# A change to a kernel

A Trainium2 kernel in raw Bass. Each change is traced through the code before it is run; then its result is given, and at the end why.

## The inputs

From the reference program:

~~~python
D_MODEL = 2048
BATCH = 1
SEQ = 256
DEPTH = 1
CTX_LEN = 256
GRID_W = 64
ATTN_HEADS = 8
ATTN_HEAD_DIM = 64
ATTN_VALUE_DIM = 2 * ATTN_HEAD_DIM
ATTN_WIDTH = ATTN_HEADS * ATTN_VALUE_DIM
QK_WIDTH = 2 * ATTN_HEADS * ATTN_HEAD_DIM
ROPE_THETA = 10000.0
Q_BLOCK = 128
POOL_WINDOWS = (2, 4, 8, 16)
POOL_GROUPS = len(POOL_WINDOWS)
POOL_WIDTH = D_MODEL // 2
POOL_GROUP_DIM = POOL_WIDTH // POOL_GROUPS
N_BRANCHES = 2
D_FF = 4 * D_MODEL
EPS = 1e-6
Q_OFF = 0
K_OFF = Q_OFF + QK_WIDTH
V_OFF = K_OFF + QK_WIDTH
P_OFF = V_OFF + ATTN_WIDTH
G_OFF = P_OFF + POOL_WIDTH
IN_WIDTH = G_OFF + N_BRANCHES * D_MODEL
DEPTH_2 = 2
N_MIXERS = 3
HEAD_DIM = 64
ROPE_DIM = HEAD_DIM // 4
ROPE_THETA_2 = 500000.0
NORM_EPS = 1e-5
A_HEADS = D_MODEL // HEAD_DIM
A_KV_HEADS = A_HEADS // 8
A_GROUP = A_HEADS // A_KV_HEADS
A_WIDTH = A_HEADS * HEAD_DIM
A_KV_WIDTH = A_KV_HEADS * HEAD_DIM
A_IN = 2 * A_WIDTH + 2 * A_KV_WIDTH
A_WINDOW = 128
A_QBLOCK = 128
B_HEADS = D_MODEL // HEAD_DIM
def setup_inputs(seed=0):
    out = dict(first_inputs(seed))
    for name, value in second_inputs(seed + 1).items():
        if name != "x":
            out[name + "_2"] = value
    return out
def setup_inputs(seed=0):
    import zlib
    import numpy as np
    out = dict(_drawn_inputs(seed))
    spreads = {}
    factors = {'q_norm_w': 4.414,
     'k_norm_w': 3.638,
     'lambda_q1': 8.0,
     'lambda_q2': 3.935,
     'norm_w_2': 8.0,
     'final_norm_w_2': 2.784,
     'a_sinks_2': 8.0,
     'b_cmp_k_pos_2': 8.0,
     'b_cmp_k_w1_2': 3.632,
     'b_cmp_k_w2_2': 3.637,
     'b_cmp_v_pos_2': 6.603}
    for name, (base, spread) in spreads.items():
        noise = np.random.default_rng([zlib.crc32(name.encode()), seed]).standard_normal(out[name].shape)
        drawn = base * np.exp(spread * noise) if base else spread * noise
        out[name] = __import__('jax').numpy.asarray(drawn.astype(out[name].dtype))
    for name, factor in factors.items():
        out[name] = (out[name] * factor).astype(out[name].dtype)
    return out
~~~

## The kernel

This version passes the check below. Parts that the changes do not touch are left out, as marked.

~~~python
from contextlib import ExitStack
import concourse.bass as bass
import concourse.mybir as mybir
import numpy as np
F32, F32R, I32 = mybir.dt.float32, mybir.dt.float32r, mybir.dt.int32
ACT = mybir.ActivationFunctionType
ALU = mybir.AluOpType
AX = mybir.AxisListType
P = 128
D = 2048
KT = D // P
NW = 512
UK = 4
L = 256
T = L // P
HEADS1, VD = 8, 128
W1 = 1024
EPS1, EPS2 = 1e-6, 1e-5
LAM_INIT = 0.8 - 0.6
HD = 64
KVG = 4
HG = 8
NC = 15
NEG = -1.0e30
B_GATES = 96
# ... lines 26 to 29 left out
UNIT, GROUP = {}, {}
UNITS = _g = 0
for _name, _nu, _ng in PHASES:
    UNIT[_name], GROUP[_name] = UNITS, _g
    UNITS, _g = UNITS + _nu, _g + _ng
BUILDS = [("ctx", 8), ("x", 8), ("heads", 4), ("pool", 4), ("mix", 8), ("mlp", 8), ("hidden", 32),
          ("a", 8), ("a_o", 8), ("b", 8), ("b_o", 8)]
BUILD = {}
_b = 0
for _name, _nb in BUILDS:
    BUILD[_name] = _b
    _b += _nb
RMS = {"rows": 0, "att1": 4, "mlp": 28, "a": 29, "b": 30, "final": 31}
ROUND_A, ROUND_B = 0, 8
FILLS = {"a_z": ((1, 1, 2), (2, 0, 0, 2), (1, 1, 1, 1), (1, 1, 1, 1)),
         "b_z": ((1, 1, 1), (0, 0, 0, 1)) + 6 * ((1, 1, 0, 0),)}
GATES_BEFORE = {"a_z": 0, "b_z": KVG}
SMALL = 19
# ... lines 48 to 53 stand in the diff
    return before, sum(tiles[:n + 1]) // 2 - before
def plus(base, step, i):
    return base if i is None else base + step * i
def dit_kernel(nc, a, out):
    ctx = ExitStack()
    sb = lambda n, s, d=F32: ctx.enter_context(nc.sbuf_tensor(n, s, d))
    sem = lambda n: ctx.enter_context(nc.semaphore(n))
    v3 = lambda ap, n: ap.rearrange("p (t n) -> p t n", n=n)
    raw = sb("raw", [P, 4, UK, NW])
    whi = sb("whi", [P, 2, UK, NW], F32R)
    wlo = sb("wlo", [P, 2, UK, NW], F32R)
    xhi = sb("xhi", [P, KT, L], F32R)
# ... lines 66 to 68 left out
    qkv = sb("qkv", [P, 10240])
# ... lines 70 to 72 left out
    ident = sb("ident", [P, P])
    cols1 = sb("cols1", [P, P])
    cols2 = sb("cols2", [P, V_END])
# ... lines 76 to 85 left out
    gate_b = sb("gate_b", [P, T, B_GATES])
    cmpk = sb("cmpk", [HD, KVG * NC])
# ... lines 88 to 122 left out
    q2, z2 = v3(big[:, 0:4096], D), v3(big[:, 4096:8192], D)
    kv_a = v3(qkv[:, 0:1024], NW)
    kv6 = v3(qkv[:, 0:3072], 1536)
    qs = v3(qkv[:, 3072:4096], NW)
    qT = qkv[0:HD, 4096:6144].rearrange("p (h t n) -> p h t n", h=HG, t=T)
    sm = v3(qkv[:, 6144:8192], L)
    pT = v3(qkv[:, 8192:9216], NW)
    kTs = qkv[0:HD, 9216:10240]
    kTw = z2[0:HD, 0, 0:1024]
    kdup = z2[:, 0, 1024:2048].rearrange("p (t g n) -> p t g n", t=T, g=KVG)
    kcT = z2[:, 1, 0:1024]
    cmpv = z2[0:NC, 1, 0:256]
    cmpk_g, cmpv_g = cols1[0:HD, 0:NC], modcol[0:NC, :]
    v_g = z2[:, 1, 256:512].rearrange("p (w t n) -> p w t n", w=2, t=T)
    blkT = z2[:, 1, 1024:1984].rearrange("p (l g c) -> p l g c", l=16, g=KVG)
    w1c = v3(rows, 256)
# ... lines 139 to 145 stand in the diff
    sm2 = v3(qkv[:, 1024:3072], L)
    sm_a = [[x[:, h, :] for h in range(HG)] for x in (sm, sm2)]
    sm3 = v3(z2[:, 0, 1024:2048], L), v3(z2[:, 1, 1024:2048], L)
    sm_b = [sm_a[0], [sm3[h // 4][:, h % 4, :] for h in range(HG)]]
    otmp = z2[:, 1, 512:1024]
    fin_w = big[:, 0:2048]
    acc = ctx.enter_context(nc.psum_tensor("acc", [P, 4, NW], F32))
    turn = ctx.enter_context(nc.psum_tensor("turn", [P, 2, NW], F32))
    aux = ctx.enter_context(nc.psum_tensor("aux", [P, 2, NW], F32))
    aux_flat = aux[:, :, :].rearrange("p b n -> p (b n)")
    turn_flat = turn[:, :, :].rearrange("p b n -> p (b n)")
    raw_in = [sem(f"raw_in{i}") for i in range(4)]
    hi_ready, lo_ready = sem("hi_ready"), sem("lo_ready")
    units_used = sem("units_used")
    acc_freed = sem("acc_freed")
    turned = sem("turned")
    hi_rounded, xt_ready = sem("hi_rounded"), sem("xt_ready")
# ... lines 163 to 178 left out
    masks_in, roped, kT_turned, kT_ready = sem("masks_in"), sem("roped"), sem("kT_turned"), sem("kT_ready")
# ... lines 180 to 183 left out
    cmp_w_in, dup_ready, cmp_turned, cmp_copied, blk_ready, hid_ready = (sem(n) for n in (
        "cmp_w_in", "dup_ready", "cmp_turned", "cmp_copied", "blk_ready", "hid_ready"))
    gelu_x, gelu_arg, gelu_tanh, gelu_done, hT_turned, hT_ready, cmp_out, cmp_stored = (sem(n) for n in (
# ... lines 187 to 191 left out
    def chained(eng, signal):
        count = [0, 0]
        def link(ins, i=None):
            count[0] += 1
            ins.then_inc(signal, 1)
            eng.wait_ge(signal, plus(count[0], count[1], i))
        def looped(per, turns):
            count[1] = per
            start = count[0]
            def end():
                assert count[0] - start == per, (count[0] - start, per)
                count[0], count[1] = start + per * turns, 0
            return end
# ... lines 205 to 207 left out
    def _(sp):
# ... lines 209 to 212 left out
        def column_blocks(name, w, first, blocks, c0=0, k_units=4, skip=0):
            with sp.Fori(0, blocks) as j:
                for k in range(k_units):
                    load(UNIT[name] + first + k, w[k * 512:(k + 1) * 512, bass.ds(c0 + j * NW, NW)], j, k_units)
# ... lines 217 to 229 left out
        for half, c0 in ((0, 2 * D), (1, 5 * D)):
            with sp.Fori(0, 2) as j:
                for k in range(4):
# ... lines 233 to 235 left out
                    for n in range(2):
                        m = 2 * k + n
                        load(u + 1 + n, a["w_mod"][(m % 4) * 512:(m % 4 + 1) * 512,
                                                   bass.ds(c0 + j * W1 + (m // 4) * NW, NW)], j, 12)
        column_blocks("wo", a["w_o"], 0, 4)
        with sp.Fori(0, 8) as e:
            for n in range(2):
                for k in range(4):
                    load(UNIT["mlp"] + 4 * n + k,
                         a["w_ff1"][k * 512:(k + 1) * 512, bass.ds(e * W1 + n * NW, NW)], e, 16)
            for n in range(4):
                for k in range(2):
                    load(UNIT["mlp"] + 8 + 2 * n + k,
                         a["w_ff2"][bass.ds(e * W1 + k * 512, 512), n * NW:(n + 1) * NW], e, 16)
# ... lines 250 to 256 stand in the diff
        sp.dma_start(out.rearrange("(t p) n -> p t n", p=P), rows3).then_inc(out_sent, 16)
        sp.wait_ge(out_sent, 16)
    @block.gpsimd
    def _(pool):
        pool.memset(neghalf[:, :], -0.5).then_inc(half_set, 1)
        pool.dma_start(rows3, a["ctx"].rearrange("(t p) n -> p t n", p=P)).then_inc(rows_in, 16)
        pool.dma_start(res3, a["x"].rearrange("(t p) n -> p t n", p=P)).then_inc(rows_in, 16)
        small = [
# ... lines 265 to 282 left out
        def root(n, width, i=None, per=0):
            pool.wait_ge(mean_ready, plus(n + 1, per, i))
            pool.tensor_tensor(rstd[:, 0:width], mean[:, 0:width], neghalf[:, 0:width], ALU.pow).then_inc(rstd_ready, 1)
        with pool.Fori(0, 4) as i:
            root(RMS["rows"], 1, i, 1)
        pool.wait_ge(turned, BUILD["x"])
# ... lines 289 to 298 left out
        pool.dma_start(ga_b, a["b_mod"][2 * D:3 * D].partition_broadcast(P)).then_inc(bias_in, 16)
        pool.dma_start(gm_b, a["b_mod"][5 * D:6 * D].partition_broadcast(P)).then_inc(bias_in, 16)
        pool.dma_start(tab[:, 0:672], a["c_masks"]).then_inc(masks_in, 16)
        pool.wait_ge(acc_freed, GROUP["wo"])
# ... lines 303 to 305 left out
        def queries(n, g):
            apart(pool, q_turned, 1 + plus(4 * n, 4, g), pool_passed)
            pool.tensor_copy(qs, q2[:, :, bass.ds(g * NW, NW)]).then_inc(qs_ready, 1)
        pool.wait_ge(roped, 1)
        with pool.Fori(0, KVG) as g:
            queries(0, g)
            apart(pool, out2, 2 + plus(4 * ROUND_A, 8, g), pool_passed)
            pool.tensor_copy(v_g[:, 0], kv_a[:, :, bass.ds(256 + g * HD, HD)]).then_inc(values_ready, 1)
        root(RMS["b"], 2)
        pool.wait_ge(turned, BUILD["b"] + 8)
        for n, (w1, w2) in enumerate((("kw1", "kw2"), ("vw1", "vw2"))):
            if n:
                pool.wait_ge(hid_ready, n)
            else:
# ... lines 320 to 326 stand in the diff
            apart(pool, out2, 2 + plus(4 * ROUND_B, 24, g), pool_passed)
            pool.tensor_copy(cmpk_g, cmpk[:, bass.ds(g * NC, NC)])
            pool.tensor_copy(cmpv_g, cmpv[:, bass.ds(g * HD, HD)])
            for n, v0 in enumerate((768, 1280)):
                ins = pool.tensor_copy(v_g[:, n], kv6[:, :, bass.ds(v0 + g * HD, HD)])
            ins.then_inc(values_ready, 1)
        pool.wait_ge(gated, 2 * KVG)
        pool.dma_start(fin_w, a["final_norm_w"].partition_broadcast(P)).then_inc(fin_in, 16)
        root(RMS["final"], 2)
    @block.scalar
    def _(act):
        for signal in (head_sq, exp1):
            act.sem_inc(signal, 1)
        link, looped = chained(act, act_chain)
        def split_halves(first, n, i=None, per=0):
            for k, half in ((h // 2, h % 2) for h in range(first, first + n)):
                if k < UNITS:
                    if half == 0:
                        act.wait_ge(raw_in[k % 4], plus(16 * (k // 4 + 1), 4 * per, i))
                    if k >= 2:
                        act.wait_ge(units_used, plus(2 * k - 3 + half, 2 * per, i))
                    on = slice(half * UK // 2, (half + 1) * UK // 2)
                    act.activation(whi[:, k % 2, on], raw[:, k % 4, on], ACT.Copy).then_inc(hi_ready, 1)
        def split(u, n, i=None, per=0):
            split_halves(2 * u, 2 * n, i, per)
# ... lines 352 to 354 left out
        def group_done(last, i=None, per=0):
            act.wait_ge(units_used, plus(2 * last + 2, 2 * per, i))
        def banks(g):
            return acc[:, 2 * (g % 2):2 * (g % 2) + 2, :]
        def build(g, k, dst, scale=None, shift=None, i=None, per=0):
# ... lines 360 to 362 left out
            if scale is None:
                act.activation(out2, bank, ACT.Copy).then_inc(hi_rounded, 1)
# ... lines 365 to 368 left out
            else:
                if g % 8 >= 2:
                    act.wait_ge(xt_ready, g - 1)
# ... lines 372 to 375 left out
                act.activation(out2, mtmp[:, g % 2, :], ACT.Copy).then_inc(hi_rounded, 1)
        act.dma_start(ident[:, :], a["c_ident"]).then_inc(c_in, 16)
# ... lines 378 to 381 left out
        act.activation(cols1[:, :], aux[:, 0, 0:P], ACT.Copy).then_inc(cols_ready, 1)
# ... lines 383 to 385 left out
        u0 = UNIT["mod1"]
        act.wait_ge(rows_in, 32)
        with act.Fori(0, 4) as i:
            act.activation(junk, arena[:, bass.ds(i * D, D)], ACT.Square, accum_out=lam[:, 6:7]).then_inc(sumsq_ready, 1)
            for n in range(2):
# ... lines 391 to 394 left out
                act.activation(modrow1[0:4, n, :], acc[0:4, 2 * n, :], ACT.Copy).then_inc(acc_freed, 1)
        act.wait_ge(setup_turned, 2)
        act.activation(cols2[:, :], aux[:, 0, 0:V_END], ACT.Copy).then_inc(cols_ready, 1)
# ... lines 398 to 405 left out
        u0 = UNIT["ctx"]
        with act.Fori(0, 2) as i:
            for n in range(2):
                split(u0 + 4 * n + 2, 4, i, 8)
                group_done(u0 + 4 * n + 3, i, 8)
                act.activation(kv_out[:, i, 2:4, n * NW:(n + 1) * NW], banks(n), ACT.Copy).then_inc(acc_freed, 1)
        for g in range(8):
            build(BUILD["x"] + g, 2 * g, xhi, lambda k: scale_x[:, k:k + 1], lambda k: shift_x[:, k:k + 1])
        u0 = UNIT["in"]
        dst = [qk6[:, 0:2, :], qk6[:, 2:4, :], v1[:, 0:2, :], u_rows]
        for g in range(8):
            split(u0 + 4 * g + 2, 4)
            group_done(u0 + 4 * g + 3)
            if g == 6:
                act.wait_ge(turned, BUILD["heads"])
            act.activation(dst[g // 2][:, :, (g % 2) * NW:(g % 2 + 1) * NW], banks(g), ACT.Copy).then_inc(acc_freed, 1)
# ... lines 422 to 425 left out
        u0, g0 = UNIT["att"], GROUP["att"]
        with act.Fori(0, HEADS1) as h:
            act.wait_ge(slab_turned, 1 + (h + 1))
            act.activation(slabT, aux_flat[:, 0:768], ACT.Copy).then_inc(slabT_ready, 1)
# ... lines 430 to 435 left out
            def copy_probs(t):
                act.wait_ge(attn_turned, plus(t + 1, T, h))
                act.activation(probT, aux[:, 0, :], ACT.Copy).then_inc(attnT_ready, 1)
            def copy_output(t):
                act.wait_ge(head_out, plus(t + 1, T, h))
                act.activation(orow[:, t, :], aux[:, 1, 0:VD], ACT.Copy).then_inc(head_sq, 1)
# ... lines 442 to 451 left out
            act.activation(gates[:, :, bass.ds(h * NW, NW)], banks(0), ACT.Tanh, scale=0.5).then_inc(acc_freed, 1)
            act.wait_ge(modcol_ready, 1 + plus(4, 1, h))
            group_done(u0 + 7, h, 8)
            act.activation(modrow2[0:4, :], acc[0:4, 2, :], ACT.Copy).then_inc(modrow_ready, 1)
# ... lines 456 to 461 left out
        u0 = UNIT["up"]
        with act.Fori(0, 4) as i:
            split(u0 + 2, 6, i, 12)
            for n in range(2):
# ... lines 466 to 468 left out
                act.activation(modrow3[0:4, n, :], turn[0:4, n, :], ACT.Copy).then_inc(modrow_ready, 1)
# ... lines 470 to 476 left out
        u0 = UNIT["mlp"]
        with act.Fori(0, 8) as e:
            for n in range(2):
                split(u0 + 4 * n + 2, 4, e, 16)
                group_done(u0 + 4 * n + 3, e, 16)
                act.activation(hid[:, :, n * NW:(n + 1) * NW], banks(n), ACT.Relu).then_inc(acc_freed, 1)
# ... lines 483 to 488 left out
        u0 = UNIT["a_in"]
        with act.Fori(0, 2) as i:
            for n in range(2):
                split(u0 + 4 * n + 2, 4, i, 8)
                group_done(u0 + 4 * n + 3, i, 8)
                act.activation(q2[:, :, bass.ds(i * W1 + n * NW, NW)], banks(n), ACT.Copy, scale=HD ** -0.5)\
                   .then_inc(acc_freed, 1)
        split_halves(2 * (u0 + 18), 8)
        group_done(u0 + 16 + 3)
        act.activation(kv_a, banks(0), ACT.Copy).then_inc(acc_freed, 1)
        def turn_keys(n, dst):
            act.wait_ge(kT_turned, n + 1)
            act.activation(dst, turn_flat[0:HD, :], ACT.Copy).then_inc(kT_ready, 1)
# ... lines 502 to 517 left out
        def copy_probs(r, g, per, p, keys):
# ... lines 519 to 521 left out
            act.activation(pT[0:n, p % 2, 0:w], turn[0:n, p % 2, 0:w], ACT.Copy).then_inc(probsT_ready[0], 1)
        def rounds(r0, keys, g, sm, name, sink=False):
# ... lines 524 to 531 left out
        def gate(u0, g):
            apart(act, units_used, plus(2 * u0 + 8, 8, g), act_passed)
            act.activation(q2[:, :, bass.ds(g * NW, NW)], banks(1), ACT.Tanh, scale=0.5).then_inc(gate_ready, 1)
        turn_keys(0, kTs)
        with act.Fori(0, KVG) as g:
            queries(0, g, "a_z")
            rounds(ROUND_A, KEYS_A, g, sm_a, "a_z", sink=True)
            gate(UNIT["a_z"], g)
        for g in range(8):
            build(BUILD["a_o"] + g, 2 * g, xhi, lambda k: 0.5)
        with act.Fori(0, 4) as i:
            split(UNIT["a_out"] + 2, 4, i, 4)
# ... lines 544 to 578 stand in the diff
            gate(UNIT["b_z"], g)
        for g in range(8):
            build(BUILD["b_o"] + g, 2 * g, xhi, lambda k: 0.5)
        with act.Fori(0, 3) as i:
            split(UNIT["b_out"] + 2, 4, i, 4)
        split(UNIT["b_out"] + 14, 2)
    @block.vector
    def _(dve):
        for signal, n in ((modcol_taken, 1), (masked2, 4), (out2_taken, 2)):
            dve.sem_inc(signal, n)
        link, looped = chained(dve, dve_chain)
        bc = lambda ap, shape: ap.to_broadcast(shape)
        def split_halves(first, n, i=None, per=0):
            for k, half in ((h // 2, h % 2) for h in range(first, first + n)):
                if k < UNITS:
                    on = slice(half * UK // 2, (half + 1) * UK // 2)
                    dve.wait_ge(hi_ready, plus(2 * k + 1 + half, 2 * per, i))
                    dve.tensor_tensor(wlo[:, k % 2, on], raw[:, k % 4, on], whi[:, k % 2, on].bitcast(F32), ALU.subtract)\
                       .then_inc(lo_ready, 1)
        def split(u, n, i=None, per=0):
            split_halves(2 * u, 2 * n, i, per)
# ... lines 600 to 602 left out
        def group_done(last, i=None, per=0):
            dve.wait_ge(units_used, plus(2 * last + 2, 2 * per, i))
        def banks(g):
            return acc[:, 2 * (g % 2):2 * (g % 2) + 2, :]
        def build(g, k, hi, lo, scale=None, shift=False, i=None, per=0):
# ... lines 608 to 610 left out
            if shift:
                dve.tensor_tensor(flat(lo), mtmp[:, g % 2, :], flat(hi).bitcast(F32), ALU.subtract).then_inc(xt_ready, 1)
            elif scale is None:
                dve.tensor_tensor(flat(lo), bank, flat(hi).bitcast(F32), ALU.subtract).then_inc(xt_ready, 1)
            else:
# ... lines 616 to 618 left out
                ins.then_inc(xt_ready, 1)
# ... lines 620 to 624 left out
        def rms_rows(n, eps, dst, src, width):
# ... lines 626 to 629 left out
            dve.tensor_scalar(mean[:, 0:T], mean[:, 0:T], 1.0 / width, eps, ALU.mult, ALU.add).then_inc(mean_ready, 1)
# ... lines 631 to 637 left out
        u0 = UNIT["mod1"]
        with dve.Fori(0, 4) as i:
            end = looped(0, 4)
            split(u0 + 2, 4, i, 8)
            dve.wait_ge(sumsq_ready, i + 1)
            dve.tensor_scalar(mean[:, 0:1], lam[:, 6:7], 1.0 / D, EPS1, ALU.mult, ALU.add).then_inc(mean_ready, 1)
# ... lines 644 to 649 left out
            dve.tensor_copy(modcol[:, bass.ds(i * 16, 16)], aux[:, 1, 0:16]).then_inc(modcol_taken, 1)
# ... lines 651 to 687 left out
        dve.tensor_scalar(angk, angk, -1.0, float(np.float32(np.pi / 2)), ALU.mult, ALU.add).then_inc(sin_arg, 1)
# ... lines 689 to 699 left out
        def prepare(h, i, root):
# ... lines 701 to 703 left out
            dve.tensor_scalar(mean[:, 0:12], mean[:, 0:12], 1.0 / HD, EPS1, ALU.mult, ALU.add).then_inc(mean_ready, 1)
# ... lines 705 to 714 left out
            dve.tensor_tensor(slab, slab, slab2, ALU.add).then_inc(slab_ready, 1)
        prepare(0, None, RMS["att1"] + 1)
        u0 = UNIT["att"]
        def head(h, i, last=False):
# ... lines 719 to 727 left out
            def output(t):
# ... lines 729 to 732 left out
                dve.tensor_scalar(mean[:, 0:1], mean[:, 0:1], 1.0 / VD, EPS1, ALU.mult, ALU.add).then_inc(mean_ready, 1)
# ... lines 734 to 752 left out
            dve.tensor_copy(modcol[:, bass.ds(h * 8, 8)], acc[:, 3, 0:8]).then_inc(modcol_taken, 1)
        with dve.Fori(0, HEADS1 - 1) as h:
            end = looped(14, HEADS1 - 1)
# ... lines 756 to 765 left out
        dve.tensor_tensor(shift_x[:, :], mc[:, 0, 0:16], cols1[:, 48:64], ALU.add).then_inc(cond_ready, 1)
        dve.wait_ge(bias_in, 32)
        for half, gate in enumerate((ga_b, gm_b)):
            u0 = UNIT["up"] + 24 * half
            with dve.Fori(0, 2) as i:
                end = looped(1, 2)
# ... lines 772 to 774 left out
                for n, (dst, g) in enumerate(((upa, cols), (upb, bass.ds(D + half * W1 + i * NW, NW)))):
                    for t in range(T):
                        ins = dve.scalar_tensor_tensor(dst[:, t, :], gates[:, t, g], 1.0, acc[:, 2 * n + t, :], ALU.add, ALU.mult)
                    ins.then_inc(acc_freed, 1) if n == 0 else link(ins, i)
                dve.tensor_tensor(rows3[:, :, cols], upa, upb, ALU.add).then_inc(acc_freed, 1)
                split(u0 + 12, 2, i, 12)
                dve.wait_ge(modcol_ready, 1 + plus(13 + 2 * half, 1, i))
                part = gate[:, bass.ds(i * W1, W1)]
                dve.tensor_tensor(part, aux_flat, part, ALU.add).then_inc(modcol_taken, 1)
# ... lines 784 to 787 left out
        u0, g0 = UNIT["wo"], GROUP["wo"]
        with dve.Fori(0, 2) as i:
            end = looped(2, 2)
            for n in range(2):
# ... lines 792 to 795 left out
                dve.tensor_tensor(res3[:, :, cols], res3[:, :, cols], mtmp, ALU.add).then_inc(acc_freed, 1)
            end()
        dve.wait_ge(acc_freed, GROUP["mlp"])
        rms_rows(RMS["mlp"], EPS1, rows3, res3, D).then_inc(normed, 1)
        for g in range(8):
            build(BUILD["mlp"] + g, 2 * g, xhi, xlo, shift=True)
        dve.wait_ge(xt_ready, BUILD["hidden"])
        link(dve.memset(yacc, 0.0))
        u0, g0 = UNIT["mlp"], GROUP["mlp"]
        with dve.Fori(0, 8) as e:
            for n in range(2):
                split(u0 + 4 * n + 2, 4, e, 16)
                dve.wait_ge(acc_freed, plus(g0 + n + 1, 6, e))
                part = hid[:, :, n * NW:(n + 1) * NW]
                dve.tensor_tensor(part, part, part, ALU.mult).then_inc(squared, 1)
            for g in range(4):
                build(BUILD["hidden"] + g, 2 * g, hhi, hlo, i=e, per=4)
            for n in range(4):
                split(u0 + 10 + 2 * n, 2, e, 16)
                group_done(u0 + 9 + 2 * n, e, 16)
                part = yacc[:, :, n * NW:(n + 1) * NW]
                dve.tensor_tensor(part, banks(n), part, ALU.add).then_inc(acc_freed, 1)
        dve.wait_ge(acc_freed, GROUP["a_in"])
        link(dve.tensor_tensor(yacc, yacc, bc(gm_b.unsqueeze(1), [P, T, D]), ALU.mult))
        link(dve.tensor_tensor(res3, res3, yacc, ALU.add))
# ... lines 821 to 843 stand in the diff
                apart(dve, scores2, plus(4 * r + p + 1, 4 * per, g), dve_passed)
                for h in (2 * p, 2 * p + 1):
                    ins = dve.tensor_tensor_reduce(out=sm[r % 2][h][:, 0:keys], in0=acc[:, p % 2, (h % 2) * L:(h % 2) * L + keys],
                                                   in1=mask, scale=1.0, scalar=3 * NEG, op0=ALU.add, op1=ALU.max,
                                                   accum_out=m8[:, r % 2, h:h + 1])
                ins.then_inc(masked2, 1)
        def less_maxima(r, g, per, sink, any_key):
            top = m8[:, r % 2, :]
            dve.wait_ge(masked2, 4 + plus(4 * r + 4, 4 * per, g))
            if sink:
                link(dve.tensor_tensor(top, top, sinks[:, bass.ds(g * HG, HG)], ALU.max), g)
# ... lines 855 to 857 left out
            if sink:
                dve.wait_ge(max2, plus(r + 1, per, g))
                dve.tensor_tensor(sk[:, r % 2, :], top, sinks[:, bass.ds(g * HG, HG)], ALU.add).then_inc(sink_arg, 1)
        def copy_probs(r, g, per, p, keys):
# ... lines 862 to 864 left out
            dve.tensor_copy(pT[0:n, p % 2, 0:w], turn[0:n, p % 2, 0:w]).then_inc(probsT_ready[1], 1)
        def outputs(r, g, per, t, sink, any_key, gate):
# ... lines 867 to 880 left out
            if not gate:
                dve.tensor_tensor(dst.rearrange("p (h d) -> p h d", h=HG), o, w, ALU.mult).then_inc(out2_taken, 1)
            else:
                dve.tensor_tensor(otmp.rearrange("p (h d) -> p h d", h=HG), o, w, ALU.mult).then_inc(out2_taken, 1)
                dve.wait_ge(out2_taken, 2 + plus(r + 1, per, g))
                link(dve.tensor_tensor(dst, dst, otmp, ALU.add), g)
        def rounds(r0, kinds, g, sm, name, sink=False):
            per = len(kinds)
            split_filled(name, 0, g)
            for j in range(-1, per):
# ... lines 891 to 894 left out
                if j + 1 < per:
                    keys, mask, _, any_key, _ = kinds[j + 1]
# ... lines 897 to 908 left out
            dve.scalar_tensor_tensor(q2[:, :, cols], q2[:, :, cols], 1.0, banks(1), ALU.add, ALU.mult).then_inc(acc_freed, 1)
            dve.wait_ge(acc_freed, plus(GROUP[name] + 1, 1, g))
            dve.wait_ge(out2_taken, 2 + plus(r0 + per, per, g))
            dve.tensor_tensor(rows3[:, :, cols], rows3[:, :, cols], q2[:, :, cols], ALU.mult).then_inc(gated, 1)
        dve.wait_ge(masks_in, 16)
        with dve.Fori(0, KVG) as g:
            end = looped(6, KVG)
# ... lines 916 to 918 left out
        for g in range(8):
            build(BUILD["a_o"] + g, 2 * g, xhi, xlo, lambda k: 0.5)
        def residual(name, turns):
            u0, g0 = UNIT[name], GROUP[name]
            with dve.Fori(0, turns) as i:
                for n in range(2):
                    split(u0 + 4 * n + 2, 4, i, 8)
                    group_done(u0 + 4 * n + 3, i, 8)
                    part = res3[:, :, bass.ds(i * W1 + n * NW, NW)]
                    dve.tensor_tensor(part, banks(g0 + n), part, ALU.add).then_inc(acc_freed, 1)
        residual("a_out", 2)
        dve.wait_ge(acc_freed, GROUP["b_att"])
# ... lines 931 to 965 stand in the diff
            for t in range(T):
                mask = causal[:, 0:P] if t == 0 else causal[:, P:3 * P]
                kinds += [(NC, cmp_mask[:, NC * t:NC * t + NC], t, cmp_any[:, t:t + 1], 0),
                          ((t + 1) * P, mask, t, None, 1), ((t + 1) * P, mask, t, None, 2)]
            rounds(ROUND_B, kinds, g, sm_b, "b_z")
            end()
        for g in range(8):
            build(BUILD["b_o"] + g, 2 * g, xhi, xlo, lambda k: 0.5)
        residual("b_out", 1)
        u0, g0 = UNIT["b_out"], GROUP["b_out"]
        for n in (2, 3):
# ... lines 977 to 979 left out
            dve.tensor_tensor(part, banks(g0 + n), part, ALU.add).then_inc(acc_freed, 1)
        dve.wait_ge(acc_freed, g0 + 4)
        link(rms_rows(RMS["final"], EPS2, rows3, res3, D))
        dve.wait_ge(fin_in, 16)
        dve.tensor_tensor(rows3, rows3, bc(fin_w.unsqueeze(1), [P, T, D]), ALU.mult).then_inc(norm_done, 1)
    @block.tensor
    def _(pe):
        for signal, n in ((modcol_ready, 1), (slab_turned, 1), (out2, 2), (q_turned, 1)):
            pe.sem_inc(signal, n)
        def multiply(u, k, k_units, bank0, k_first=0, hi=xhi, lo=xlo, i=None, per=0, width=NW, tiles=range(UK)):
            for kk in tiles:
                if kk % 2 == 0:
                    pe.wait_ge(lo_ready, plus(2 * u + 1 + kk // 2, 2 * per, i))
                kt = k_first + UK * k + kk
                w_hi, w_lo = whi[:, u % 2, kk, 0:width], wlo[:, u % 2, kk, 0:width]
                for t in range(T):
                    bank = acc[:, bank0 + t, 0:width]
                    tok = slice(t * P, (t + 1) * P)
                    pe.matmul(bank, hi[:, kt, tok], w_hi, start=kt == k_first, stop=False, skip_group_check=True)
                    pe.matmul(bank, hi[:, kt, tok], w_lo, start=False, stop=False, skip_group_check=True)
                    mm = pe.matmul(bank, lo[:, kt, tok], w_hi, start=False, stop=kt == k_first + UK * k_units - 1,
                                   skip_group_check=True)
                if kk % 2 == 1:
                    mm.then_inc(units_used, 1)
        def product(u0, g, k_units, k_first=0, hi=xhi, lo=xlo, built=None, i=None, per=0, g_count=0, g_per=0, width=NW):
            if g_count >= 2:
                pe.wait_ge(acc_freed, plus(g_count - 1, g_per, i))
            for k in range(k_units):
                if built is not None:
                    built(k)
                multiply(u0 + k, k, k_units, 2 * (g % 2), k_first, hi, lo, i, per, width)
# ... lines 1011 to 1027 left out
        def turn_rows(name, src, pairs=8, i=None, per=0, ready=None):
            for g in range(pairs):
# ... lines 1030 to 1032 left out
                if n >= 2:
                    pe.wait_ge(xt_ready, plus(n - 1, per, i))
# ... lines 1035 to 1039 left out
        def built(name, i=None, per=0):
            return lambda k: pe.wait_ge(xt_ready, plus(BUILD[name] + 2 * k + 2, per, i))
        def groups(name, turns, first=0, build=None, i_width=2):
            with pe.Fori(0, turns) as i:
                for n in range(2):
                    product(UNIT[name] + 4 * (first + n), GROUP[name] + first + n, 4, built=built(build), i=i, per=8,
                            g_count=GROUP[name] + first + n, g_per=2)
        pe.wait_ge(c_in, 64)
        pe.transpose(aux[:, 0, 0:P], vec1, ident[:, :]).then_inc(setup_turned, 1)
        pe.wait_ge(modw_ready, 1)
        with pe.Fori(0, 4) as i:
# ... lines 1051 to 1053 left out
            pe.wait_ge(acc_freed, plus(2, 2, i))
# ... lines 1055 to 1057 left out
        pe.transpose(aux[:, 0, 0:V_END], vec2[0:V_END, :], ident[0:V_END, 0:V_END]).then_inc(setup_turned, 1)
# ... lines 1059 to 1064 left out
        pe.wait_ge(acc_freed, GROUP["att"])
# ... lines 1066 to 1075 left out
        u0, g0 = UNIT["att"], GROUP["att"]
        with pe.Fori(0, HEADS1) as h:
            def fill(k):
                if k == 0:
                    pe.wait_ge(acc_freed, plus(g0, 1, h))
                multiply(u0 + 2 * k, k, 4, 0, i=h, per=8)
                condition(u0 + 2 * k + 1, k, acc[:, 2, :], h, 8)
            def scores(t):
                pe.wait_ge(exp1, 1 + (plus(t, T, h)))
                for c in range(2):
                    on = slice(c * HD, (c + 1) * HD)
# ... lines 1087 to 1125 left out
        for g in range(4):
            n = BUILD["pool"] + g
            pe.wait_ge(xt_ready, n - 1)
# ... lines 1129 to 1133 left out
        pe.wait_ge(xt_ready, BUILD["mix"])
        pe.wait_ge(acc_freed, GROUP["up"])
        u0, g0 = UNIT["up"], GROUP["up"]
        with pe.Fori(0, 4) as i:
            for k in range(4):
                if k % 2 == 0:
                    pe.wait_ge(acc_freed, plus(g0 + k // 2 - 1, 2, i))
# ... lines 1141 to 1151 left out
        pe.wait_ge(acc_freed, GROUP["wo"])
# ... lines 1153 to 1157 left out
        u0, g0 = UNIT["mlp"], GROUP["mlp"]
        with pe.Fori(0, 8) as e:
# ... lines 1160 to 1163 left out
            for n in range(4):
                product(u0 + 8 + 2 * n, n, 2, 0, hhi, hlo, built("hidden", e, 4), e, 16, g0 + 2 + n, 6)
        pe.wait_ge(normed, 6)
        turn_rows("a", rows3)
        groups("a_in", 2, build="a")
        u0, g0 = UNIT["a_in"], GROUP["a_in"]
        product(u0 + 16, 0, 4, built=built("a"), g_count=g0 + 4)
        def turn_keys(keys, n):
            for g in range(KVG):
                for t in range(T):
# ... lines 1174 to 1180 stand in the diff
                if b >= 2:
                    fill(0, b - 2)
                    apart(pe, qT_ready, plus(4 * n + b - 1, 4, g), pe_passed)
                for h in range(2):
                    for t in range(T):
                        o = (2 * h + t) * P
                        hh = 2 * b + h
                        mm = pe.transpose(turn[0:HD, b % 2, o:o + P], qs[:, t, hh * HD:(hh + 1) * HD], ident[:, :])
# ... lines 1189 to 1191 left out
        def scores(r, g, per, p, kind):
            keys, t, kT, _ = kind
# ... lines 1194 to 1205 left out
        def outputs(r, g, per, p, kind):
            keys, _, _, v_of = kind
# ... lines 1208 to 1245 left out
        def filler(name, g):
            done = [0]
            def fill(part, n):
                for _ in range(FILLS[name][part][n]):
                    k, kk = divmod(done[0], UK)
                    done[0] += 1
                    if k == 0 and kk == 0:
                        pe.wait_ge(acc_freed, plus(GROUP[name], 1, g))
                    multiply(UNIT[name] + k, k, 4, 2, i=g, per=4, tiles=(kk,))
# ... lines 1255 to 1260 stand in the diff
            pe.wait_ge(values_ready, g + 1)
            v_of = lambda k: v_g[:, 0, k]
            rounds(ROUND_A, [(n * P, n - 1, kTs[:, bass.ds(g * L, n * P)], v_of) for n in (1, 2)], g, sm_a,
                   fill)
        pe.wait_ge(gated, KVG)
        turn_rows("a_o", rows3)
# ... lines 1267 to 1307 stand in the diff
            pe.wait_ge(values_ready, g + (KVG + 1))
            v_of = [lambda k, n=n: v_g[:, n, k] for n in range(2)]
            kinds = []
            for t in range(T):
                kinds.append((NC, t, cmpk_g, lambda k: cmpv_g))
                kinds += [((t + 1) * P, t, kT[:, bass.ds(g * L, (t + 1) * P)], v) for kT, v in zip((kTs, kTw), v_of)]
            rounds(ROUND_B, kinds, g, sm_b, fill)
        pe.wait_ge(gated, 2 * KVG)
        turn_rows("b_o", rows3)
        groups("b_out", 2, build="b_o")
    ctx.close()
def shape_constants():
# ... lines 1320 to 1331 left out
    half = HD // 2
# ... lines 1333 to 1335 left out
    for n, pos in enumerate((tok // 64, tok % 64)):
# ... lines 1337 to 1382 left out
~~~

## The check

Each version is built for the chip and then run in the instruction-level simulator with its race detector on. The run must end, and the outputs must be finite and agree with the reference within bounds. A version can fail by a data race, a semaphore race, a deadlock, NaN or inf, wrong values, a read of memory that it has not written, or a refusal by the build. The simulator fills memory that was never written with NaN and refuses most reads of bytes that still belong to an earlier tile.

## Change 1, to the kernel above

~~~diff
--- before.py
+++ after.py
@@ -48,6 +48,8 @@
 KEYS_A = (P, 2 * P)
 KEYS_B = (NC, P, P, NC, 2 * P, 2 * P)
 V_NORM1, V_NORM2, V_NORM_A, V_NORM_B, V_POOL, V_SUBLN, V_KPOS, V_VPOS, V_END = 0, 16, 32, 48, 64, 72, 73, 89, 105
+STEPS = {0: ("turn", 0), 2: ("hidden", 0), 4: ("turn_hidden", 0), 5: ("out", 0), 6: ("turn", 1), 8: ("hidden", 1),
+         10: ("turn_hidden", 1), 11: ("out", 1), 12: ("keys", 1), 14: ("keys", 2)}
 def halves_filled(name, n):
     tiles = [sum(part) for part in FILLS[name]]
     before = sum(tiles[:n]) // 2
@@ -139,7 +141,7 @@
     w2c = qkv[:, 8192:8448].rearrange("p (w k n) -> p w k n", w=2, k=2)
     hx, hy, hz = sm[0:60, 0, :], sm[0:60, 1, :], sm[0:60, 2, :]
     hT = v3(qkv[:, 6144 + 768:6144 + 888], 60)
-    rope_t = [qkv[:, 6144 + 512 * n:6144 + 512 * (n + 1)] for n in range(4)]
+    rope_t = [qkv[:, 8448 + 128 * n:8448 + 128 * (n + 1)] for n in range(4)]
     causal, windowed = tab[:, 0:384], tab[:, 384:640]
     cmp_mask, cmp_any = tab[:, 640:670], tab[:, 670:672]
     sk = silu_c[:, :, 0:8]
@@ -250,7 +252,8 @@
         column_blocks("a_in", a["a_w_in"], 0, 5)
         column_blocks("a_z", a["a_w_in"], 0, 4, c0=D + 2 * KVG * HD)
         column_blocks("a_out", a["a_w_out"], 0, 4)
-        column_blocks("b_att", a["b_w_in"], 0, 8)
+        column_blocks("b_att", a["b_w_in"], 0, 4, c0=D)
+        column_blocks("b_att", a["b_w_in"], 16, 4)
         column_blocks("b_z", a["b_w_in"], 0, 4, c0=D + 6 * KVG * HD + B_GATES)
         column_blocks("b_out", a["b_w_out"], 0, 4)
         sp.wait_ge(norm_done, 1)
@@ -320,7 +323,7 @@
                 pool.wait_ge(out2, 2 + 4 * ROUND_B)
             pool.dma_start(w1c, a[w1].rearrange("(k p) n -> p k n", p=P)).then_inc(cmp_w_in, 16)
             pool.dma_start(w2c[:, n], a[w2].rearrange("(k p) n -> p k n", p=P)).then_inc(cmp_w_in, 16)
-        pool.wait_ge(roped, 2)
+        pool.wait_ge(roped, 3)
         pool.wait_ge(cmp_stored, 2)
         with pool.Fori(0, KVG) as g:
             queries(4, g)
@@ -544,35 +547,41 @@
         for g in range(8):
             build(BUILD["b"] + g, 2 * g, xhi, lambda k: cols2[:, V_NORM_B + k:V_NORM_B + k + 1])
         u0, g0 = UNIT["b_att"], GROUP["b_att"]
-        with act.Fori(0, 2) as i:
-            for n in range(2):
-                split(u0 + 4 * n + 2, 4, i, 8)
-                group_done(u0 + 4 * n + 3, i, 8)
-                act.activation(q2[:, :, bass.ds(i * W1 + n * NW, NW)], banks(g0 + n), ACT.Copy, scale=HD ** -0.5)\
+        for n in range(3):
+            split(u0 + 4 * n + 2, 4)
+            group_done(u0 + 4 * n + 3)
+            act.activation(kv6[:, :, n * NW:(n + 1) * NW], banks(g0 + n), ACT.Copy).then_inc(acc_freed, 1)
+        split(u0 + 12 + 2, 4)
+        group_done(u0 + 12 + 3)
+        act.activation(gate_b[:, :, :], banks(g0 + 3)[:, :, 0:B_GATES], ACT.Sigmoid).then_inc(acc_freed, 1)
+        def step(kind, n):
+            if kind == "turn":
+                act.wait_ge(cmp_turned, n + 1)
+                act.activation(kcT, turn_flat, ACT.Copy).then_inc(cmp_copied, 1)
+            elif kind == "hidden":
+                act.wait_ge(hid_ready, n + 1)
+                act.activation(hx, aux[0:60, 0, 0:256], ACT.Copy).then_inc(gelu_x, 1)
+                act.wait_ge(gelu_arg, n + 1)
+                act.activation(hy, hy, ACT.Tanh, scale=0.7978845608028654).then_inc(gelu_tanh, 1)
+            elif kind == "turn_hidden":
+                act.wait_ge(hT_turned, n + 1)
+                act.activation(hT, v3(aux[:, 1, 0:120], 60), ACT.Copy).then_inc(hT_ready, 1)
+            elif kind == "out":
+                act.wait_ge(cmp_out, n + 1)
+                if n == 0:
+                    act.activation(cmpk[:, :], aux[0:HD, 0, 0:60], ACT.Copy).then_inc(cmp_stored, 1)
+                else:
+                    act.activation(cmpv, aux[0:NC, 0, 0:256], ACT.Copy).then_inc(cmp_stored, 1)
+            else:
+                turn_keys(n, (kTs, kTw)[n - 1])
+        for u in range(16):
+            split(u0 + 16 + u + 2, 1)
+            if u in STEPS:
+                step(*STEPS[u])
+            if u % 4 == 3:
+                group_done(u0 + 16 + u)
+                act.activation(q2[:, :, u // 4 * NW:(u // 4 + 1) * NW], banks(g0 + u // 4), ACT.Copy, scale=HD ** -0.5)\
                    .then_inc(acc_freed, 1)
-        for n in range(3):
-            split(u0 + 16 + 4 * n + 2, 4)
-            group_done(u0 + 16 + 4 * n + 3)
-            act.activation(kv6[:, :, n * NW:(n + 1) * NW], banks(g0 + n), ACT.Copy).then_inc(acc_freed, 1)
-        split_halves(2 * (u0 + 28 + 2), 8)
-        group_done(u0 + 28 + 3)
-        act.activation(gate_b[:, :, :], banks(g0 + 3)[:, :, 0:B_GATES], ACT.Sigmoid).then_inc(acc_freed, 1)
-        for n in range(2):
-            act.wait_ge(cmp_turned, n + 1)
-            act.activation(kcT, turn_flat, ACT.Copy).then_inc(cmp_copied, 1)
-            act.wait_ge(hid_ready, n + 1)
-            act.activation(hx, aux[0:60, 0, 0:256], ACT.Copy).then_inc(gelu_x, 1)
-            act.wait_ge(gelu_arg, n + 1)
-            act.activation(hy, hy, ACT.Tanh, scale=0.7978845608028654).then_inc(gelu_tanh, 1)
-            act.wait_ge(hT_turned, n + 1)
-            act.activation(hT, v3(aux[:, 1, 0:120], 60), ACT.Copy).then_inc(hT_ready, 1)
-            act.wait_ge(cmp_out, n + 1)
-            if n == 0:
-                act.activation(cmpk[:, :], aux[0:HD, 0, 0:60], ACT.Copy).then_inc(cmp_stored, 1)
-            else:
-                act.activation(cmpv, aux[0:NC, 0, 0:256], ACT.Copy).then_inc(cmp_stored, 1)
-        turn_keys(1, kTs)
-        turn_keys(2, kTw)
         with act.Fori(0, KVG) as g:
             queries(4, g, "b_z")
             rounds(ROUND_B, KEYS_B, g, sm_b, "b_z")
@@ -821,23 +830,26 @@
         rms_rows(RMS["a"], EPS2, rows3, res3, D).then_inc(normed, 1)
         for g in range(8):
             build(BUILD["a"] + g, 2 * g, xhi, xlo, lambda k: cols2[:, V_NORM_A + k:V_NORM_A + k + 1])
-        with dve.Fori(0, 4) as i:
-            split(UNIT["a_in"] + 2, 4, i, 4)
-        split_halves(2 * (UNIT["a_in"] + 18), 8)
-        dve.wait_ge(acc_freed, GROUP["a_z"])
-        def rotate(x, n_heads):
+        def rotate(x, n_heads, i=None):
             x1, x2 = x[:, :, :, 0:ROT], x[:, :, :, ROT:2 * ROT]
             shape = [P, T, n_heads, ROT]
             cos, sin = (bc(w[:, :, :].unsqueeze(2), shape) for w in (ropc, rops))
             tmp = [r[:, 0:T * n_heads * ROT].rearrange("p (t h d) -> p t h d", t=T, d=ROT) for r in rope_t]
             for dst, src, w in ((tmp[0], x1, cos), (tmp[1], x2, sin), (tmp[2], x2, cos), (tmp[3], x1, sin)):
                 ins = dve.tensor_tensor(dst, src, w, ALU.mult)
-            link(ins)
+            link(ins, i)
             dve.tensor_tensor(x1, tmp[0], tmp[1], ALU.subtract)
             ins = dve.tensor_tensor(x2, tmp[2], tmp[3], ALU.add)
             return ins
         heads_of = lambda x, n: x.rearrange("p t (h d) -> p t h d", h=n)
-        link(rotate(heads_of(q2, 32), 32))
+        with dve.Fori(0, 4) as i:
+            end = looped(2, 4)
+            split(UNIT["a_in"] + 2, 4, i, 4)
+            dve.wait_ge(acc_freed, GROUP["a_in"] + 1 + i)
+            link(rotate(heads_of(q2[:, :, bass.ds(i * NW, NW)], HG), HG, i), i)
+            end()
+        split_halves(2 * (UNIT["a_in"] + 18), 8)
+        dve.wait_ge(acc_freed, GROUP["a_z"])
         rotate(heads_of(kv_a[:, :, 0:256], KVG), KVG).then_inc(roped, 1)
         def maxima(r, g, per, sm, keys, mask, pairs):
             for p in pairs:
@@ -931,35 +943,46 @@
         rms_rows(RMS["b"], EPS2, rows3, res3, D).then_inc(normed, 1)
         for g in range(8):
             build(BUILD["b"] + g, 2 * g, xhi, xlo, lambda k: cols2[:, V_NORM_B + k:V_NORM_B + k + 1])
-        with dve.Fori(0, 7) as i:
+        with dve.Fori(0, 4) as i:
             split(UNIT["b_att"] + 2, 4, i, 4)
-        split_halves(2 * (UNIT["b_att"] + 30), 8)
-        dve.wait_ge(acc_freed, GROUP["b_z"])
-        link(rotate(heads_of(q2, 32), 32))
-        link(rotate(heads_of(kv6[:, :, 512:768], KVG), KVG))
-        rotate(heads_of(kv6[:, :, 1024:1280], KVG), KVG).then_inc(roped, 1)
-        for n in range(2):
-            if n:
-                dve.wait_ge(cmp_turned, n)
+        def twice(n):
             src = kv6[:, :, n * 256:(n + 1) * 256].rearrange("p t (g d) -> p t g d", g=KVG)
             dve.tensor_copy(kdup[:, :, :, 0:HD], src)
             dve.tensor_copy(kdup[:, :, :, HD:P], src).then_inc(dup_ready, 1)
-            dve.wait_ge(cmp_copied, n + 1)
-            pos = cols2[:, V_KPOS + 16 * n:V_KPOS + 16 * n + 16]
-            for half in range(2):
-                on = slice(half * HD, (half + 1) * HD)
-                kc = kcT[on, :].rearrange("p (g c m two) -> p two m g c", g=KVG, c=16, two=2)[:, half]
-                for l in range(2):
-                    ins = dve.tensor_tensor(blkT[on, 8 * l:8 * l + 8], kc[:, :, :, l:l + NC],
-                                            bc(pos[on, 8 * l:8 * l + 8].unsqueeze(2).unsqueeze(3), [HD, 8, KVG, NC]), ALU.add)
-            ins.then_inc(blk_ready, 1)
-            dve.wait_ge(gelu_x, n + 1)
-            link(dve.tensor_tensor(hy, hx, hx, ALU.mult))
-            link(dve.tensor_scalar(hy, hy, 0.044715, 1.0, ALU.mult, ALU.add))
-            dve.tensor_tensor(hy, hy, hx, ALU.mult).then_inc(gelu_arg, 1)
-            dve.wait_ge(gelu_tanh, n + 1)
-            link(dve.tensor_scalar(hy, hy, 0.5, 0.5, ALU.mult, ALU.add))
-            dve.tensor_tensor(hz, hx, hy, ALU.mult).then_inc(gelu_done, 1)
+        def step(kind, n):
+            if kind == "turn":
+                dve.wait_ge(cmp_copied, n + 1)
+                pos = cols2[:, V_KPOS + 16 * n:V_KPOS + 16 * n + 16]
+                for half in range(2):
+                    on = slice(half * HD, (half + 1) * HD)
+                    kc = kcT[on, :].rearrange("p (g c m two) -> p two m g c", g=KVG, c=16, two=2)[:, half]
+                    for l in range(2):
+                        ins = dve.tensor_tensor(blkT[on, 8 * l:8 * l + 8], kc[:, :, :, l:l + NC],
+                                                bc(pos[on, 8 * l:8 * l + 8].unsqueeze(2).unsqueeze(3), [HD, 8, KVG, NC]), ALU.add)
+                ins.then_inc(blk_ready, 1)
+                if n == 0:
+                    twice(1)
+            elif kind == "hidden":
+                dve.wait_ge(gelu_x, n + 1)
+                link(dve.tensor_tensor(hy, hx, hx, ALU.mult))
+                link(dve.tensor_scalar(hy, hy, 0.044715, 1.0, ALU.mult, ALU.add))
+                dve.tensor_tensor(hy, hy, hx, ALU.mult).then_inc(gelu_arg, 1)
+                dve.wait_ge(gelu_tanh, n + 1)
+                link(dve.tensor_scalar(hy, hy, 0.5, 0.5, ALU.mult, ALU.add))
+                dve.tensor_tensor(hz, hx, hy, ALU.mult).then_inc(gelu_done, 1)
+        dve.wait_ge(acc_freed, GROUP["b_att"] + 3)
+        twice(0)
+        link(rotate(heads_of(kv6[:, :, 512:768], KVG), KVG))
+        rotate(heads_of(kv6[:, :, 1024:1280], KVG), KVG).then_inc(roped, 1)
+        dve.wait_ge(roped, 2)
+        for u in range(16):
+            split(UNIT["b_att"] + 16 + u + 2, 1)
+            if u in STEPS:
+                step(*STEPS[u])
+            if u % 4 == 3:
+                dve.wait_ge(acc_freed, GROUP["b_att"] + 5 + u // 4)
+                ins = rotate(heads_of(q2[:, :, u // 4 * NW:(u // 4 + 1) * NW], HG), HG)
+                link(ins) if u < 15 else ins.then_inc(roped, 1)
         with dve.Fori(0, KVG) as g:
             end = looped(20, KVG)
             kinds = []
@@ -1174,7 +1197,6 @@
                     mm = pe.transpose(turn_flat[0:HD, g * L + t * P:g * L + (t + 1) * P], keys[:, t, g * HD:(g + 1) * HD],
                                       ident[:, :])
             mm.then_inc(kT_turned, 1)
-            pe.wait_ge(kT_ready, n + 1)
         def queries(n, g, fill):
             apart(pe, qs_ready, plus(n + 1, 1, g), pe_passed)
             for b in range(4):
@@ -1255,6 +1277,7 @@
             return fill
         pe.wait_ge(roped, 1)
         turn_keys(kv_a, 0)
+        pe.wait_ge(kT_ready, 1)
         with pe.Fori(0, KVG) as g:
             fill = filler("a_z", g)
             queries(0, g, fill)
@@ -1267,41 +1290,51 @@
         groups("a_out", 2, build="a_o")
         pe.wait_ge(normed, 7)
         turn_rows("b", rows3)
-        groups("b_att", 2, build="b")
         u0, g0 = UNIT["b_att"], GROUP["b_att"]
         for n in range(4):
-            product(u0 + 16 + 4 * n, g0 + n, 4, built=built("b"), g_count=g0 + 4 + n, width=NW if n < 3 else B_GATES)
-        for n in range(2):
-            pe.wait_ge(dup_ready, n + 1)
-            pe.wait_ge(xt_ready, BUILD["b_o"])
-            for g in range(KVG):
-                for t in range(T):
-                    mm = pe.transpose(turn_flat[:, g * L + t * P:g * L + (t + 1) * P], kdup[:, t, g, :], ident[:, :])
-            mm.then_inc(cmp_turned, 1)
-            pe.wait_ge(blk_ready, n + 1)
-            pe.wait_ge(cmp_w_in, 32 * (n + 1))
-            for l in range(16):
-                mm = pe.matmul(aux[0:60, 0, 0:256], blkT[:, l].rearrange("p g c -> p (g c)"), w1c[:, l, :],
-                               start=l == 0, stop=l == 15)
-            mm.then_inc(hid_ready, 1)
-            pe.wait_ge(gelu_done, n + 1)
-            for k in range(2):
-                mm = pe.transpose(aux[:, 1, k * 60:(k + 1) * 60], hz[:, k * P:(k + 1) * P], ident[0:60, 0:60])
-            mm.then_inc(hT_turned, 1)
-            pe.wait_ge(hT_ready, n + 1)
-            if n == 0:
+            product(u0 + 4 * n, g0 + n, 4, built=built("b"), g_count=g0 + n, width=NW if n < 3 else B_GATES)
+        def step(kind, n):
+            if kind == "turn":
+                pe.wait_ge(dup_ready, n + 1)
+                for g in range(KVG):
+                    for t in range(T):
+                        mm = pe.transpose(turn_flat[:, g * L + t * P:g * L + (t + 1) * P], kdup[:, t, g, :], ident[:, :])
+                mm.then_inc(cmp_turned, 1)
+            elif kind == "hidden":
+                pe.wait_ge(blk_ready, n + 1)
+                pe.wait_ge(cmp_w_in, 32 * (n + 1))
+                for l in range(16):
+                    mm = pe.matmul(aux[0:60, 0, 0:256], blkT[:, l].rearrange("p g c -> p (g c)"), w1c[:, l, :],
+                                   start=l == 0, stop=l == 15)
+                mm.then_inc(hid_ready, 1)
+            elif kind == "turn_hidden":
+                pe.wait_ge(gelu_done, n + 1)
                 for k in range(2):
-                    mm = pe.matmul(aux[0:HD, 0, 0:60], w2c[:, 0, k, :], hT[:, k, :], start=k == 0, stop=k == 1)
+                    mm = pe.transpose(aux[:, 1, k * 60:(k + 1) * 60], hz[:, k * P:(k + 1) * P], ident[0:60, 0:60])
+                mm.then_inc(hT_turned, 1)
+            elif kind == "out":
+                pe.wait_ge(hT_ready, n + 1)
+                if n == 0:
+                    for k in range(2):
+                        mm = pe.matmul(aux[0:HD, 0, 0:60], w2c[:, 0, k, :], hT[:, k, :], start=k == 0, stop=k == 1)
+                else:
+                    for g in range(KVG):
+                        for k in range(2):
+                            mm = pe.matmul(aux[0:NC, 0, g * HD:(g + 1) * HD], hT[:, k, g * NC:(g + 1) * NC], w2c[:, 1, k, :],
+                                           start=k == 0, stop=k == 1)
+                mm.then_inc(cmp_out, 1)
             else:
-                for g in range(KVG):
-                    for k in range(2):
-                        mm = pe.matmul(aux[0:NC, 0, g * HD:(g + 1) * HD], hT[:, k, g * NC:(g + 1) * NC], w2c[:, 1, k, :],
-                                       start=k == 0, stop=k == 1)
-            mm.then_inc(cmp_out, 1)
-            pe.wait_ge(cmp_stored, n + 1)
-        pe.wait_ge(roped, 2)
-        turn_keys(kv6[:, :, 512:768], 1)
-        turn_keys(kv6[:, :, 1024:1280], 2)
+                pe.wait_ge(roped, 2)
+                pe.wait_ge(kT_ready, n)
+                turn_keys(kv6[:, :, 512 * n:512 * n + 256], n)
+        pe.wait_ge(xt_ready, BUILD["b_o"])
+        for u in range(16):
+            if u % 4 == 0:
+                pe.wait_ge(acc_freed, g0 + 4 + u // 4 - 1)
+            multiply(u0 + 16 + u, u % 4, 4, 2 * ((g0 + u // 4) % 2))
+            if u in STEPS:
+                step(*STEPS[u])
+        pe.wait_ge(kT_ready, 3)
         with pe.Fori(0, KVG) as g:
             fill = filler("b_z", g)
             queries(4, g, fill)
~~~

### Trace

1. The hunks in order.
   - `STEPS`: maps positions in a 16-unit loop to compression steps.
   - `rope_t`: four tiles of 512 columns at qkv 6144 become four of 128 at 8448.
   - Loads for `b_att`: columns from D first (units 0-15), then columns from 0 (units 16-31).
   - gpsimd: `roped` 2 becomes 3.
   - scalar: kv6 and gates come first, then q2 units interleaved with `step`.
   - vector, a_in: q2 is rotated per 512 columns inside the loop.
   - vector, b_att: kv6 rotates first, then steps and q2 rotations are interleaved.
   - tensor: `turn_keys` loses its `kT_ready` wait, the a phase waits outside, the b phase interleaves, and the `cmp_stored` and `cmp_turned` waits go.

2. Are the smaller `rope_t` tiles large enough? The old 512 equals T * 32 * ROT, so ROT = 8, half of ROPE_DIM 16. With 8 heads the need is 2*8*8 = 128, and with 4 heads 64. Both fit. The last tile ends at 8960.

3. Does 8448:8960 collide? `w2c` is 8192:8448 and ends exactly there. `kTs` starts at 9216, `hT` ends at 7032 and kv6 ends at 3072. Of the views used in the a and b phases, only `pT` (8192:9216) overlaps. In either phase its first write needs scores, which need qT, qs and then `roped` 1 or 3. That increment sits on the final add of the last rotate, so the temporaries are dead. The old tiles would have hit `hx`/`hy` under interleaving; the new ones do not.

4. Loads. Blocks at D + 0, 512, 1024 are the kv6 columns. Block 3 starts at D + 1536 = D + 6*KVG*HD, the gates, of which 96 columns are used. The second call has first=16, c0=0, the 2048 q columns. Total 32 units, as before.

5. Do the prefetch counts join up? The a_out loop ends at its unit 17, which is b_att unit 1. Scalar: n = 0, 1, 2 split 2-5, 6-9, 10-13, then 14-17, then one unit each for 18-33. Vector: four turns give 2-17, then 18-33. The old last call also ended at 33. The count is continuous.

6. The chain semaphore in the a_in loop: `looped(2, 4)` expects two links per turn. `rotate` links once with i and the caller once. Turn 0 waits start+1 and start+2, turn 1 start+3 and start+4, turn 3 start+7 and start+8. The wait `GROUP["a_in"] + 1 + i` needs the scalar copy of block i, which comes after splitting units 4i+2..4i+5, the same units the vector engine has just served. No cycle. The scalar engine writes block i+1 while block i is rotated; the columns are disjoint.

7. acc banks in b_att. Product n waits for `acc_freed` g0+n-1 and uses pair (g0+n)%2, last used by group g0+n-2. The loop at u=0, 4, 8, 12 waits g0+3, 4, 5, 6 and uses the same parity as group g0+4+u//4. Scalar reads `banks(g0 + u // 4)`, the same pair. `kt` runs 4*(u%4)+kk, so start and stop fall at 0 and 15. Correct.

8. Can the interleaving lock?
   - Vector waits `acc_freed` g0+3, given before scalar splits 14-17. It then issues `twice(0)` and the two kv6 rotates; `roped` is 2.
   - u=0: PE multiplies unit 16, waits `dup_ready` 1, transposes. Scalar splits 18 and copies kcT. Vector serves lo of 18, builds blkT, then runs `twice(1)`.
   - u=2: PE needs lo of 18, done, then `blk_ready` 1. Scalar and vector split 20 before their hidden step, so gelu finishes.
   - u=3: scalar frees g0+5; vector waits g0+5.
   - u=4: PE multiplies 20 and waits `gelu_done` 1. u=5: it waits `hT_ready` 1 from scalar u=4.
   - u=6-11 repeat this with n=1.
   - u=12 and 14: PE waits `roped` 2 and `kT_ready` 1, then 2; scalar copies keys at the same positions. u=15: scalar splits 33 after PE uses 31, then frees g0+8, and vector raises `roped` to 3.
   Every producer precedes its consumer.

9. Was the removed `cmp_stored` wait needed? Hidden 1 at u=8 overwrites aux bank 0, read by the scalar copy at u=5. PE waits `blk_ready` 2, raised after vector waits `cmp_copied` 2, raised by the scalar copy at u=6, behind u=5. The Trainium skill's TensorE page calls ScalarE's queue strict FIFO, so the read has ended. After out 1 at u=11, the `kT_ready` 2 wait at u=14 comes from scalar u=12, behind the u=11 copy.

10. turn banks. The first transpose waits `xt_ready` for all b builds. Turn 1 waits `dup_ready` 2, raised after vector saw `cmp_copied` 1. Keys 1 overwrites the banks copied at `cmp_copied` 2; PE passed `blk_ready` 2 at u=8. Keys 2 waits `kT_ready` 2, and the rounds wait 3. The slice 512*n gives 512 and 1024, matching the old calls.

11. SBUF reuse. `twice(1)` overwrites kdup after `cmp_copied` 1, which follows PE's transposes. kcT is rewritten at u=6, after PE saw `dup_ready` 2; the blkT reads of kcT are already behind `blk_ready` 1. blkT 1 follows `gelu_x` 1 and so hid_ready 1. cmpv overlays kcT at u=11, ordered by `blk_ready` 2, `hid_ready` 2. hz is rewritten after `hT_turned` 1, hT after `cmp_out` 1. kTw (z2 row 0, 0:1024) misses kdup (1024:2048).

12. Do rounds start too early for acc? PE's last acc wait is g0+6. Before any scores, `queries` waits `qs_ready`, which pool raises only after `roped` 3 and `cmp_stored` 2; vector had waited g0+8. The fillers wait `GROUP["b_z"]` themselves. `roped` is raised only by the vector engine, so its waits at 2 and 3 have ordered increments.

13. Forecast. Every hazard traced closes. The riskiest access is PE's overwrite of aux bank 0 at u=8 without `cmp_stored`; it is closed by `dve.wait_ge(cmp_copied, n + 1)` feeding `blk_ready`. Left-out lines of `load` and `apart` leave small uncertainty. A pass is expected.

Verdict before the run: it passes the check (chance of passing: 87 in 100).

### Result

The version passed the check.

## Why change 1 passed

A near version failed with a data race:

~~~text
PsumBankConflict: PSUM bank conflict (core 0): Activation READ(acc) and the earlier PE WRITE(acc) both use PSUM bank 0, partitions 0-31, and nothing orders them: the earlier instruction is PE instruction #9189 and engine Activation is only synchronized with PE instructions through #9170.
Prior Instruction I-9338 :  PE Matmult out=[dt.float32@acc_set:[[2048, 128], [1, 512]]] in=[dt.float32r@whi_set+1536:[[4096, 128], [1, 512]], dt.float32r@xhi_set+768:[[4096, 128], [1, 128]]] start_tensor_calc=False stop_tensor_calc=False tile_size=(128, 128) tile_position=(0, 0) 
[cut]
~~~

From that version to this one:

~~~diff
--- before.py
+++ after.py
@@ -1332,5 +1332,5 @@
             if u % 4 == 0:
                 pe.wait_ge(acc_freed, g0 + 4 + u // 4 - 1)
-            multiply(u0 + 16 + u, u % 4, 4, 2 * (u // 4 % 2))
+            multiply(u0 + 16 + u, u % 4, 4, 2 * ((g0 + u // 4) % 2))
             if u in STEPS:
                 step(*STEPS[u])
~~~

The easiest place to break was the pairing of `acc` banks in the new 16-unit tensor loop. That loop calls `multiply` directly, so it must choose the pair itself. The scalar engine drains `banks(g0 + u // 4)`, and the gate product before the loop uses pair `(g0+3)%2`. The line `multiply(u0 + 16 + u, u % 4, 4, 2 * ((g0 + u // 4) % 2))` uses the parity of the scalar reads, so at u=0 it takes the pair that the gates do not hold.

The near version wrote `2 * (u // 4 % 2)`, which differs only if `g0` is odd. `PHASES` is left out, but the one-line difference implies it. With `g0` odd the gates lie in banks 0 and 1. At u=0 tensor waits only for `acc_freed` g0+3, which covers the three kv6 copies and not the gate copy, yet the near version writes bank 0.

The message shows `xhi_set+768` (kt 3) and `whi_set+1536` (buffer 0, kk 3). The first matmul there is the 19th of its unit, and 9170 + 19 = 9189. That fits unit 16 against the gate read.

The rule comes from the message: two engines on one PSUM bank and the same partitions need an order. The PSUM page of the Trainium skill says the same by bank and quadrant.

On a chip. No chip run of this version is shown, and a pass in the simulator leaves that open.

The trace in hindsight. The forecast was right. Step 7 decided it: it checked that the loop's bank pair has the parity of the scalar reads, and that the waits run g0+3 to g0+6. It did not ask whether `g0` is odd, and the version holds for either value.

One line of step 1 is false. It puts under tensor that "the `cmp_stored` and `cmp_turned` waits go"; the removed `dve.wait_ge(cmp_turned, n)` stood on the vector engine, and tensor only increments that semaphore. Step 11 still closes that `kdup` overwrite through `cmp_copied` 1.

Step 13 named the aux bank 0 overwrite as riskiest; the near failure was in `acc`. The pass settles the doubt about the unprinted `load` and `apart` lines for the simulator only.

To carry over. When a grouped PSUM product is unrolled into single units, check that the writer's bank index uses the same group base as the reader's and as the product before it, and which group's release its first wait really covers.
